# A change to a kernel

A Trainium2 kernel in raw Bass. Each change is traced through the code before it is run; then its result is given, and at the end why.

## The inputs

From the reference program:

~~~python
D_MODEL = 1024
BATCH = 1
SEQ = 512
DEPTH = 1
D_MIX = D_MODEL
HEAD_DIM = 64
N_Q_HEADS = 8
N_KV_HEADS = 2
Q_PER_KV = N_Q_HEADS // N_KV_HEADS
D_ATTN = N_Q_HEADS * HEAD_DIM
D_CONV = D_MIX - D_ATTN
CONV_WIDTH = 31
WINDOW = 128
BLOCK = 128
N_BUCKETS = 32
MAX_EXACT = N_BUCKETS // 2
MAX_DISTANCE = 128
D_FF = int(math.ceil(8 * D_MODEL / 3 / 256) * 256)
EPS = 1e-6
D_Q = N_Q_HEADS * HEAD_DIM
D_KV = N_KV_HEADS * HEAD_DIM
D_IN = D_Q + 2 * D_KV + 2 * D_CONV
A_GROUPS = 4
A_GROUP_DIM = 128
A_WIDTH = A_GROUPS * A_GROUP_DIM
CHUNK = 128
N_HEADS = 4
HEAD_DIM_2 = 128
B_WIDTH = N_HEADS * HEAD_DIM_2
KV_LATENT = 256
ROT_DIM = HEAD_DIM_2 // 4
IDX_HEADS = 4
IDX_DIM = 64
IDX_ROT = IDX_DIM // 4
TOPK_MAX = 256
Q_BLOCK = 128
ROPE_THETA = 500000.0
N_BRANCHES = 2
PEER_HEADS = 8
PEER_KEY_DIM = 256
PEER_HALF = PEER_KEY_DIM // 2
N_KEYS = 128
N_EXPERTS = N_KEYS * N_KEYS
PEER_TOPK = 16
PEER_BLOCK = 128
IN_WIDTH = sum(SPLITS)
_drawn_inputs = setup_inputs
def setup_inputs(seed=0):
    out = dict(first_inputs(seed))
    for name, value in second_inputs(seed + 1).items():
        if name != "x":
            out[name + "_2"] = value
    return out
def setup_inputs(seed=0):
    import zlib
    import numpy as np
    out = dict(_drawn_inputs(seed))
    spreads = {}
    factors = {'conv_ln_b': 3.159,
     'attn_sinks': 7.174,
     'norm1_g_2': 5.615,
     'v_norm_g_2': 25.198,
     'v_norm_b_2': 24.584,
     'spatial_b_2': 2.785,
     'kv_norm_g_2': 8.0,
     'q_norm_g_2': 8.0,
     'k_norm_g_2': 8.0,
     'norm2_g_2': 56.396}
    for name, (base, spread) in spreads.items():
        noise = np.random.default_rng([zlib.crc32(name.encode()), seed]).standard_normal(out[name].shape)
        drawn = base * np.exp(spread * noise) if base else spread * noise
        out[name] = __import__('jax').numpy.asarray(drawn.astype(out[name].dtype))
    for name, factor in factors.items():
        out[name] = (out[name] * factor).astype(out[name].dtype)
    return out
~~~

## The kernel

This version passes the check below. Parts that the changes do not touch are left out, as marked.

~~~python
import math
from contextlib import ExitStack
import numpy as np
import concourse.bass as bass
from concourse import mybir
F32 = mybir.dt.float32
F32R = mybir.dt.float32r
I32 = mybir.dt.int32
U32 = mybir.dt.uint32
ALU = mybir.AluOpType
ACT = mybir.ActivationFunctionType
AX_X = mybir.AxisListType.X
P = 128
T = 512
NT = T // P
D = 1024
KD = D // P
EPS = 1e-6
NEG = -1e30
TAKEN = -3e38
HD = 64
# ... lines 22 to 25 left out
CC = 4
# ... lines 27 to 29 left out
GR = 4
TOPK = min(256, T // 4)
# ... lines 32 to 48 left out
NQ = 4
# ... lines 50 to 58 left out
NGATHER = 4
# ... lines 60 to 63 left out
RING = 2
# ... lines 65 to 90 left out
def block_pair_kernel(nc, A, onehot_rows, inv_freq, out):
    ctx = ExitStack()
    with ctx:
        def sb(name, shape, dt=F32, scope=ctx):
            return scope.enter_context(nc.sbuf_tensor(name, shape, dt))
        sems = {}
        def s(name):
            if name not in sems:
                sems[name] = ctx.enter_context(nc.semaphore(name))
            return sems[name]
# ... lines 101 to 104 left out
        def wait_full(eng, key):
            n = number[key]
            eng.wait_ge(s(f"full{n % 8}"), n // 8 + 1)
            return banks[n % 8]
        def wait_read(eng, key):
            n = number[key]
            eng.wait_ge(s(f"free{n % 8}"), n // 8 + 1)
        def frees(key):
            return s(f"free{number[key] % 8}")
        units = []
        unit_at = {}
        def unit(key, k, n, parts):
            unit_at[key] = len(units)
            units.append((k, n, parts))
# ... lines 119 to 121 left out
        QT = NH * HD // P
# ... lines 123 to 125 left out
        for kv in range(2):
            cols = win[QT][:, :, kv * HD:(kv + 1) * HD]
# ... lines 128 to 135 left out
        for c in range(KF):
            unit(("wg", c), KD, P, [(0, A["w_gate"][c])])
            unit(("wu", c), KD, P, [(0, A["w_up"][c])])
        DOWN = [(0, 8), (8, 16), (16, KF)]
# ... lines 140 to 152 stand in the diff
            unit(("wa", c), 4, 2 * P, [(0, A["w_a_out_2"][c])])
            unit(("wb", c), 4, 2 * P, [(0, A["w_b_out_2"][c])])
        for c in range(KD):
# ... lines 156 to 164 left out
        def heads_of(i, per):
            first = (i // 2) * 2 * per + i % 2
# ... lines 167 to 169 left out
        ident = sb("ident", [P, P])
# ... lines 171 to 174 left out
        hT = sb("hT", [P, KD, T])
        XH = sb("XH", [P, KD, T], F32R)
        XL = sb("XL", [P, KD, T], F32R)
# ... lines 178 to 180 left out
        xn = sb("xn", [P, RING, T])
# ... lines 182 to 188 left out
        vec_col, at = {}, 0
# ... lines 190 to 218 left out
        with ExitStack() as sc:
            ug = sb("ug", [P, GR, T], F32, sc)
            gt = sb("gt", [P, 2 * KD, T], F32, sc)
            vga = sb("vga", [P, 4, T], F32, sc)
            vv = sb("vv", [P, NT, P], F32, sc)
            qkT = sb("qkT", [P, 5, T], F32, sc)
            qiT = sb("qiT", [P, 3, T], F32, sc)
            rl = sb("rl", [P, 2, T], F32, sc)
            pT2 = sb("pT2", [P, NT, 4, P], F32, sc)
            wT = sb("wT", [P, GR, P], F32, sc)
            wukv = sb("wukv", [P, 2, 2 * P], F32, sc)
            gkv = sb("gkv", [P, 2 * P], F32, sc)
            gqk = sb("gqk", [P, 2, P], F32, sc)
            causal = sb("causal", [P, P], F32, sc)
# ... lines 233 to 239 stand in the diff
            m8 = sb("m8", [P, 8], F32, sc)
        pflat = pT2[:, :, :, :].rearrange("p a b c -> p (a b c)")
        gvb = pflat[:, 0:1024].rearrange("p (a n) -> p a n", a=2)
        wsr = pflat[:, 1024:1536].rearrange("p (g n) -> p g n", g=GR)
        bsb = pflat[:, 1536:2048].rearrange("p (g n) -> p g n", g=GR)
# ... lines 245 to 257 stand in the diff
        gidx = sb("gidx", [P, HS], U32, late)
        ggate = sb("ggate", [P, HS], F32, late)
        gdot = sb("gdot", [P, HS], F32, late)
# ... lines 261 to 309 left out
        def _(pe):
            taken = [0]
            def take(*key):
                n = taken[0]
                taken[0] += 1
                number[key] = n
                if n >= 8:
                    pe.wait_ge(s(f"free{n % 8}"), n // 8)
                return banks[n % 8]
            def full(last, *key):
                last.then_inc(s(f"full{number[key] % 8}"), 1)
            def split(out, wh, wl, xh, xl, first, last, begins=False):
                mm = pe.matmul(out, wh, xh, start=first, stop=False)
                if begins:
                    mm.then_inc(s("w_begun"), 1)
                pe.matmul(out, wh, xl, start=False, stop=False)
                return pe.matmul(out, wl, xh, start=False, stop=last)
            def unit_views(key):
                u = unit_at[key]
# ... lines 329 to 341 stand in the diff
            def tile(unit_key, key, tokens=T, **kw):
                out = take(*key)
                full(project(unit_key, out[:, 0:tokens], tokens=tokens, **kw), *key)
# ... lines 345 to 364 left out
            def first_projections():
# ... lines 366 to 371 left out
                wh, wl = unit_views(("v", 0))
# ... lines 373 to 449 left out
            def feed_forward():
# ... lines 451 to 453 left out
                for c in range(KD):
                    out = take("y", 1, c)
                    for j, (k0, k1) in enumerate(DOWN):
                        wh, wl = unit_views(("wd", c, j))
# ... lines 458 to 469 left out
            def turn_back(i):
                t, half = i // 2, i % 2
                out = take("hn", i)
# ... lines 473 to 479 stand in the diff
                    for t in range(NT):
# ... lines 481 to 509 stand in the diff
                    for t in (2 * i, 2 * i + 1):
                        for j in range(2):
                            if i == 0:
                                wait_read(pe, ("cT", j))
# ... lines 514 to 525 stand in the diff
                    out = take("z", t)
                    for g in range(GR):
# ... lines 528 to 576 stand in the diff
                        for c in (2 * u, 2 * u + 1):
                            out = take(name, c)
                            full(project((name, u), out[:, :], col=(c % 2) * P, x0=4 * j,
                                         ready=("branch_lo", 4 * j) if c == 0 else None), name, c)
# ... lines 581 to 626 left out
            def down():
                outs = {}
                for x in range(NEXP):
# ... lines 630 to 632 left out
                    for t in range(NTD):
                        tok = slice(t * P, (t + 1) * P)
                        for half in range(2):
                            cols = slice(half * 512, half * 512 + 512)
                            if x == 0:
                                outs[t, half] = take("y2", t, half)
                            mm = split(outs[t, half][:, :], GH[:, x % NGA, tok], GL[:, x % NGA, tok],
                                       WH[:, u % NW, cols], WL[:, u % NW, cols], x == 0, x == NEXP - 1,
                                       begins=t == half == 0)
# ... lines 642 to 647 left out
            attention()
            conv_tail()
# ... lines 650 to 656 stand in the diff
            up_and_gates()
            down()
        def store(eng):
            eng.wait_ge(s("rows_used"), 2 * HS)
            eng.dma_start(out[0, TD:T, :], h_nat[:, NTD, :]).then_inc(s("stored"), 16)
            for t in range(NTD):
                for half in range(2):
                    wait_read(eng, ("y2", t, half))
# ... lines 665 to 667 left out
        def _(sp):
# ... lines 669 to 693 left out
            def second_inputs():
# ... lines 695 to 701 left out
                sp.dma_start(gqk[:, 0, :], A["q_norm_g_2"].partition_broadcast(P)).then_inc(s("gains_landed"), 16)
                sp.dma_start(gqk[:, 1, :], A["k_norm_g_2"].partition_broadcast(P)).then_inc(s("gains_landed"), 16)
                sp.dma_start(gvb[:, 0, :], A["v_norm_g_2"].partition_broadcast(P)).then_inc(s("gains_landed"), 16)
                sp.dma_start(gvb[:, 1, :], A["v_norm_b_2"].partition_broadcast(P)).then_inc(s("gains_landed"), 16)
                sp.dma_start(bsb[:, :, :], A["spatial_b_2"].partition_broadcast(P)).then_inc(s("gains_landed"), 16)
                sp.dma_start(wsr[:, :, :], A["spatial_w_2"][0].rearrange("g t s -> t g s")).then_inc(s("wsr_landed"), 16)
# ... lines 708 to 710 left out
            def load_weighing(x):
                if x >= NAG:
                    sp.wait_ge(s("ga"), x - NAG + 1)
                sp.wait_ge(s(f"a_out{x % NAC}"), 16 * (x // NAC + 1))
                sp.dma_start(ar[:, x % NAG, :], ad[x]).then_inc(s(f"ag_landed{x % NAG}"), 16)
# ... lines 716 to 722 stand in the diff
                wait_read(sp, ("wa", c))
                wait_read(sp, ("wb", c))
            sp.wait_ge(s("merged"), KD)
            sp.dma_start(skn[:, :, :], A["peer_subkeys_2"][0].rearrange("h a n d -> n (h a) d")).then_inc(
                s("subkeys_landed"), 16)
            for u in range(unit_at[("u", 0)], unit_at[("u", NEXP - 1)] + 1):
                stream(u)
                if u == unit_at[("wq", 4)]:
                    sp.wait_ge(s("x_lo"), 4 * KD)
                    sp.dma_start(gain_row, A["norm2_row"].partition_broadcast(P)).then_inc(s("gain_row_landed"), 16)
# ... lines 733 to 749 left out
        def _(pool):
# ... lines 751 to 796 left out
        def _(act):
            cast = [0]
            arrived = [0] * NR
            def cast_to(key_or_u, ahead=1):
                u1 = key_or_u if type(key_or_u) is int else unit_at[key_or_u] + ahead
                while cast[0] <= min(u1, len(units) - 1):
                    u = cast[0]
                    k, n, parts = units[u]
                    arrived[u % NR] += 16 * len(parts)
                    act.wait_ge(s(f"w_landed{u % NR}"), arrived[u % NR])
                    if u >= NW:
                        act.wait_ge(s("w_begun"), u - NW + 2)
                    act.activation(WH[:, u % NW, 0:k * n], wraw[:, u % NR, 0:k * n], ACT.Copy).then_inc(s("w_hi"), 1)
                    cast[0] += 1
# ... lines 811 to 933 left out
            def root(dst, src, n, signal):
                act.activation(dst, src, ACT.Sqrt, bias=eps[:, 0:1], scale=1.0 / n).then_inc(s(signal), 1)
            def second_projections():
                high_of_norm(2)
                for f in range(2):
# ... lines 939 to 948 stand in the diff
                    act.activation(vga[:, t, 0:256], src[:, 0:256], ACT.Square, accum_out=css[:, t:t + 1])
                    act.activation(qi[:, t, 0:4, :], src[:, 256:512].rearrange("p (h d) -> p h d", h=4), ACT.Copy)
                    act.activation(ck[:, t, :], src[:, 0:256], ACT.Copy).then_inc(frees(("ci", t)), 1)
                wait_read(act, ("ci", NT - 1))
# ... lines 953 to 1015 stand in the diff
                            wait_full(act, ("yb", b - 1))
                        act.activation(pT2[:, kt, :, :].rearrange("p h q -> p (h q)"), src[:, :], ACT.Copy).then_inc(
                            frees(("pT2", b, kt)), 1)
# ... lines 1019 to 1024 stand in the diff
                for c in range(4):
                    act.activation(XH[:, c, :], ug[:, c, :], ACT.Copy).then_inc(s("branch_hi"), 1)
                wait_read(act, ("yb", NT - 1))
                for c in range(4):
                    act.activation(XH[:, 4 + c, :], qkT[:, c, :], ACT.Copy).then_inc(s("branch_hi"), 1)
                cast_to(("wb", 3))
                wait_full(act, ("wb", KD - 1))
                for c in range(KD):
                    act.wait_ge(s("merged"), c + 1)
                    act.activation(XH[:, c, :], y[:, c, :], ACT.Copy).then_inc(s("merged_hi"), 1)
# ... lines 1035 to 1124 left out
            def high_weighed(x):
# ... lines 1126 to 1128 left out
                act.activation(GH[:, x % NGA, :], ga[:, x % 2, :], ACT.Copy).then_inc(s("ga_hi"), 1)
# ... lines 1130 to 1137 left out
            attention()
            conv_tail()
            residual(0, 2, lambda c: ("wo", c))
# ... lines 1141 to 1147 stand in the diff
            up_and_gates()
            down()
        @block.vector
        def _(dve):
            links = [0]
            def link(ins):
                links[0] += 1
                ins.then_inc(s("dve_link"), 1)
                dve.wait_ge(s("dve_link"), links[0])
# ... lines 1157 to 1311 left out
            def angles():
# ... lines 1313 to 1319 left out
                for f in range(2):
# ... lines 1321 to 1327 left out
                    link(dve.tensor_scalar(r, r, quarter * 2 * math.pi, PI_BELOW, ALU.add, ALU.min))
                    dve.tensor_scalar(r, r, -PI_BELOW, None, ALU.max).then_inc(s("angles"), 1)
            def rotate(x, half, at, heads, signal=None):
# ... lines 1331 to 1337 stand in the diff
                link(dve.tensor_tensor(tmp[3], x1, sn, ALU.mult))
                dve.tensor_tensor(x1, tmp[0], tmp[1], ALU.subtract)
                last = dve.tensor_tensor(x2, tmp[2], tmp[3], ALU.add)
                last.then_inc(signal, 1) if signal else link(last)
            def second_projections():
                angles()
                dve.wait_ge(s("gains_landed"), 6 * 16)
                dve.wait_ge(s("c_root"), 1)
                link(dve.reciprocal(crs, crs))
# ... lines 1347 to 1368 stand in the diff
                    wait_read(dve, ("kv", i))
                for t in range(NT):
                    sqs = gt[:, 8 + 2 * t:8 + 2 * t + 2, :].rearrange("p a b -> p (a b)")[:, 0:5 * P].rearrange(
                        "p (h d) -> p h d", h=5)
                    link(dve.tensor_tensor(sqs, qk[:, t, :, :], qk[:, t, :, :], ALU.mult))
                    last = dve.tensor_reduce(kss[:, 5 * t:5 * t + 5], sqs, AX_X, ALU.add)
                last.then_inc(s("k_squares"), 1)
                dve.wait_ge(s("k_root"), 1)
                link(dve.reciprocal(krs, krs))
                for t in range(NT):
                    x = qk[:, t, :, :]
# ... lines 1380 to 1385 stand in the diff
                    z = gt[:, 8 + t, :].rearrange("p (g n) -> p g n", g=GR)
                    dve.tensor_tensor(z, src[:, :].rearrange("p (g n) -> p g n", g=GR), bsb[:, :, :], ALU.add).then_inc(
# ... lines 1388 to 1432 stand in the diff
                    dve.wait_ge(s("branch_hi"), c + 1)
                    dve.tensor_tensor(XL[:, c, :], src, XH[:, c, :].bitcast(F32), ALU.subtract).then_inc(
                        s("branch_lo"), 1)
                for c in range(KD):
                    wait_read(dve, ("gt", c))
                    wait_read(dve, ("gt", KD + c))
                    src = wait_full(dve, ("wa", c))
                    dve.tensor_tensor(y[:, c, :], src[:, :], gt[:, c, :], ALU.mult).then_inc(frees(("wa", c)), 1)
                    src = wait_full(dve, ("wb", c))
                    dve.tensor_tensor(gt[:, KD + c, :], src[:, :], gt[:, KD + c, :], ALU.mult).then_inc(
# ... lines 1443 to 1453 left out
            def best16(src, work, values, indices, made, ranked):
                first, rest, second = {}, {}, {}
# ... lines 1456 to 1650 left out
            def down():
# ... lines 1652 to 1658 left out
                for i in range(2 * NTD):
                    src = wait_full(dve, ("y2", i // 2, i % 2))
                    cols = slice(i % 2 * 512, i % 2 * 512 + 512)
                    dve.tensor_tensor(o_sb[:, i // 2, cols], src[:, :], h_nat[:, i // 2, cols], ALU.add).then_inc(
# ... lines 1663 to 1668 left out
            norm(1, 3, "ffn_pre")
            feed_forward()
# ... lines 1671 to 1677 stand in the diff
            gate_matrices()
            down()
def kernel(**inputs):
# ... lines 1681 to 1685 left out
    def tiles(w, n=P):
        k, cols = w.shape[0] // P, w.shape[1] // n
# ... lines 1688 to 1697 left out
    laid["w_in_2_u"] = tiles(w2[:, 0:512])
# ... lines 1699 to 1721 left out
~~~

## The check

Each version is built for the chip and then run in the instruction-level simulator with its race detector on. The run must end, and the outputs must be finite and agree with the reference within bounds. A version can fail by a data race, a semaphore race, a deadlock, NaN or inf, wrong values, a read of memory that it has not written, or a refusal by the build. The simulator fills memory that was never written with NaN and refuses most reads of bytes that still belong to an earlier tile.

## Change 1, to the kernel above

~~~diff
--- before.py
+++ after.py
@@ -140,13 +140,13 @@
         for c in range(KD):
             for j, (k0, k1) in enumerate(DOWN):
                 unit(("wd", c, j), k1 - k0, P, [(0, A["w_down"][c][:, k0:k1, :])])
-        for c in range(4):
-            unit(("u2", c), KD, P, [(0, A["w_in_2_u"][c])])
         for n, name in ((2, "ci"), (1, "qn"), (0, "vn")):
             for j in range(4):
                 unit((name, j), 2, 512, [(0, A["w_in_2_vqc"][n][:, 2 * j:2 * j + 2, :])])
             if name == "ci":
                 unit(("kw", 0), KD, 68, [(0, A["w_in_2_kw"][0])])
+                for c in range(4):
+                    unit(("u2", c), KD, P, [(0, A["w_in_2_u"][c])])
         for c in range(16):
             unit(("gt", c), KD, P, [(0, A["w_in_2_gates"][c])])
         for c in range(4):
@@ -233,7 +233,8 @@
             ck = sb("ck", [P, NT, 2 * P], F32, sc)
             widx = sb("widx", [P, NT, 4], F32, sc)
             cosin = sb("cosin", [P, 2, NT, NROT], F32, sc)
-            st2 = sb("st2", [P, 96], F32, sc)
+            st2 = sb("st2", [P, 112], F32, sc)
+            isc1 = sb("isc1", [P, 2 * P], F32, sc)
             posi = sb("posi", [P, NT], I32, sc)
             posf = sb("posf", [P, NT], F32, sc)
             invb = sb("invb", [P, NROT], F32, sc)
@@ -245,13 +246,18 @@
         yflat = y[:, :, :].rearrange("p a b -> p (a b)")
         qk = yflat[:, 0:NT * 5 * P].rearrange("p (t h d) -> p t h d", t=NT, h=5)
         qi = yflat[:, NT * 5 * P:NT * 5 * P + NT * 6 * HD].rearrange("p (t h d) -> p t h d", t=NT, h=6)
-        isc, madd = xn[:, 0, :], xn[:, 1, :]
+        xnflat = xn[:, :, :].rearrange("p a n -> p (a n)")
+        isc = [causal[:, :], isc1[:, :], xnflat[:, 0:3 * P], xnflat[:, 3 * P:7 * P]]
+        kwT = rl[0:68, 1, :]
+        vflat = vga[:, :, :].rearrange("p a n -> p (a n)")
+        att = [vflat[:, at:at + 4 * (b + 1) * P].rearrange("p (h n) -> p h n", h=4)
+               for b, at in enumerate((0, 4 * P, 0, 0))]
         cnT = sq
         def rt_angle(f):
             return rt[:, f * P:f * P + NT * NROT]
         css, kss, vsum, vss = st2[:, 0:4], st2[:, 4:24], st2[:, 24:28], st2[:, 28:32]
         crs, krs, vrs, nmean = st2[:, 32:36], st2[:, 36:56], st2[:, 56:60], st2[:, 60:64]
-        amax, ansum, arec = st2[:, 64:68], st2[:, 68:72], st2[:, 72:76]
+        amax, ansum, arec = ([st2[:, at + 16 * b:at + 4 + 16 * b] for b in range(2)] for at in (64, 68, 72))
         vmean = st2[:, 76:80]
         late = ctx.enter_context(ExitStack())
         ac = sb("ac", [P, NAC, TD], F32, late)
@@ -329,13 +335,13 @@
                 k, n, _ = units[u]
                 wait_low(pe, u)
                 return [w[:, u % NW, 0:k * n].rearrange("p (k n) -> p k n", k=k) for w in (WH, WL)]
-            def project(key, out, k0=0, col=0, first=True, last=True, x0=0, ready=None, tokens=T):
+            def project(key, out, k0=0, col=0, cols=P, first=True, last=True, x0=0, ready=None, tokens=T):
                 wh, wl = unit_views(key)
                 n = units[unit_at[key]][0]
                 for k in range(n):
                     if ready:
                         pe.wait_ge(s(ready[0]), ready[1] + k + 1)
-                    mm = split(out, wh[:, k, col:col + P], wl[:, k, col:col + P], XH[:, x0 + k, 0:tokens],
+                    mm = split(out, wh[:, k, col:col + cols], wl[:, k, col:col + cols], XH[:, x0 + k, 0:tokens],
                                XL[:, x0 + k, 0:tokens],
                                first and k == 0, last and k == n - 1, begins=k == 0 and col == 0)
                 return mm
@@ -473,7 +479,7 @@
                 for k in range(4):
                     mm = pe.transpose(out[:, k * P:(k + 1) * P], hT[:, half * 4 + k, t * P:(t + 1) * P], ident[:, :])
                 full(mm, "hn", i)
-            def natural(name, key0):
+            def natural(name, between):
                 outs = [take(name, t) for t in range(NT)]
                 for j in range(4):
                     wh, wl = unit_views((name, j))
@@ -481,29 +487,51 @@
                         tok = slice(t * P, (t + 1) * P)
                         for i in range(2):
                             k = 2 * j + i
+                            if name == "ci" and t == 0:
+                                pe.wait_ge(s("x_lo"), 2 * KD + k + 1)
                             mm = split(outs[t][:, :], XH[:, k, tok], XL[:, k, tok], wh[:, i, :], wl[:, i, :], k == 0,
                                        k == KD - 1, begins=t == i == 0)
                         if j == 3:
                             full(mm, name, t)
-            def second_projections():
-                for c in range(4):
-                    tile(("u2", c), ("u2", c), ready=("x_lo", 2 * KD) if c == 0 else None)
-                natural("ci", 1536)
+                    if j in between:
+                        index_scores(between[j])
+            def u2(c):
+                tile(("u2", c), ("u2", c))
+            def index_keys():
                 out = take("kw", 0)
-                wh, wl = unit_views(("kw", 0))
+                full(project(("kw", 0), out[0:68, :], cols=68), "kw", 0)
+                u2(0)
+                pe.wait_ge(s("kw_copied"), 1)
+                out = take("kwn", 0)
                 for t in range(NT):
-                    for k in range(KD):
-                        mm = split(out[:, t * 68:(t + 1) * 68], XH[:, k, t * P:(t + 1) * P], XL[:, k, t * P:(t + 1) * P],
-                                   wh[:, k, :], wl[:, k, :], k == 0, k == KD - 1, begins=t == k == 0)
-                full(mm, "kw", 0)
-                natural("qn", 1024)
+                    mm = pe.transpose(out[:, t * 68:(t + 1) * 68], kwT[:, t * P:(t + 1) * P], ident[0:68, 0:68])
+                full(mm, "kwn", 0)
+            def index_scores(b):
+                n = (b + 1) * P
+                if b == 1:
+                    for h in range(3):
+                        wait_read(pe, ("iT", h))
+                for h in range(4):
+                    out = take("ix", b, h)
+                    half = slice((h % 2) * HD, (h % 2) * HD + HD)
+                    full(pe.matmul(out[:, 0:n], qiT[half, h // 2, b * P:(b + 1) * P], qiT[half, 2, 0:n], start=True,
+                                   stop=True), "ix", b, h)
+            def index_transposes():
+                pe.wait_ge(s("rotated"), 1)
+                for h in range(3):
+                    out = take("iT", h)
+                    for t in range(NT):
+                        mm = pe.transpose(out[:, t * P:(t + 1) * P],
+                                          qi[:, t, 2 * h:2 * h + 2, :].rearrange("p h d -> p (h d)"), ident[:, :])
+                    full(mm, "iT", h)
+            def latent():
                 pe.wait_ge(s("cn_made"), NT)
                 for j in range(2):
                     out = take("cT", j)
                     for t in range(NT):
                         mm = pe.transpose(out[:, t * P:(t + 1) * P], ck[:, t, j * P:(j + 1) * P], ident[:, :])
                     full(mm, "cT", j)
-                natural("vn", 512)
+            def keys_and_values():
                 pe.wait_ge(s("wukv_landed"), 32)
                 for i in range(2):
                     out = take("kv", i)
@@ -514,12 +542,31 @@
                             mm = pe.matmul(out[:, (t % 2) * 256:(t % 2) * 256 + 256], cnT[:, j, t * P:(t + 1) * P],
                                            wukv[:, j, :], start=j == 0, stop=j == 1)
                     full(mm, "kv", i)
-            def second_transposes():
+            def second_projections():
+                natural("ci", {})
+                index_keys()
+                u2(1)
+                u2(2)
+                index_transposes()
+                latent()
+                u2(3)
+                index_scores(1)
+                keys_and_values()
+                natural("qn", {0: 2, 1: 3})
                 pe.wait_ge(s("spatial_masked"), 1)
                 out = take("wT", 0)
                 for g in range(GR):
                     mm = pe.transpose(out[:, g * P:(g + 1) * P], wsr[:, g, :], ident[:, :])
                 full(mm, "wT", 0)
+                natural("vn", {})
+            def head_transposes():
+                pe.wait_ge(s("rotated"), 2)
+                for h in range(5):
+                    out = take("hT", h)
+                    for t in range(NT):
+                        mm = pe.transpose(out[:, t * P:(t + 1) * P], qk[:, t, h, :], ident[:, :])
+                    full(mm, "hT", h)
+            def spatial():
                 wait_read(pe, ("wT", 0))
                 for t in range(NT):
                     pe.wait_ge(s("v_normed"), t + 1)
@@ -528,49 +575,50 @@
                         mm = pe.matmul(out[:, g * P:(g + 1) * P], vga[:, t, g * P:(g + 1) * P], wT[:, g, :],
                                        start=True, stop=True)
                     full(mm, "z", t)
-                pe.wait_ge(s("rotated"), 2)
-                for h in range(3):
-                    out = take("iT", h)
-                    for t in range(NT):
-                        mm = pe.transpose(out[:, t * P:(t + 1) * P],
-                                          qi[:, t, 2 * h:2 * h + 2, :].rearrange("p h d -> p (h d)"), ident[:, :])
-                    full(mm, "iT", h)
-                for h in range(5):
-                    out = take("hT", h)
-                    for t in range(NT):
-                        mm = pe.transpose(out[:, t * P:(t + 1) * P], qk[:, t, h, :], ident[:, :])
-                    full(mm, "hT", h)
+            def gates(first, end):
+                for c in range(first, end):
+                    tile(("gt", c), ("gt", c))
+            def sparse_scores(b):
+                n = (b + 1) * P
+                if b == 0:
+                    for h in range(5):
+                        wait_read(pe, ("hT", h))
+                for h in range(4):
+                    out = take("at", b, h)
+                    full(pe.matmul(out[:, 0:n], qkT[:, h, b * P:(b + 1) * P], qkT[:, 4, 0:n], start=True, stop=True),
+                         "at", b, h)
+            def sparse_values(b):
+                pe.wait_ge(s("probs2"), b + 1)
+                for kt in range(b + 1):
+                    out = take("pT2", b, kt)
+                    for h in range(4):
+                        mm = pe.transpose(out[:, h * P:(h + 1) * P], att[b][:, h, kt * P:(kt + 1) * P], ident[:, :])
+                    full(mm, "pT2", b, kt)
+                out = take("yb", b)
+                for kt in range(b + 1):
+                    wait_read(pe, ("pT2", b, kt))
+                    mm = pe.matmul(out[:, :], vv[:, kt, :], pT2[:, kt, :, :].rearrange("p h q -> p (h q)"),
+                                   start=kt == 0, stop=kt == b)
+                full(mm, "yb", b)
             def sparse_attention():
-                for b in range(NT):
-                    n = (b + 1) * P
-                    tok = slice(b * P, (b + 1) * P)
-                    if b == 0:
-                        for h in range(3):
-                            wait_read(pe, ("iT", h))
-                        for h in range(5):
-                            wait_read(pe, ("hT", h))
-                    for h in range(4):
-                        out = take("ix", b, h)
-                        half = slice((h % 2) * HD, (h % 2) * HD + HD)
-                        full(pe.matmul(out[:, 0:n], qiT[half, h // 2, tok], qiT[half, 2, 0:n], start=True, stop=True),
-                             "ix", b, h)
-                    for h in range(4):
-                        out = take("at", b, h)
-                        full(pe.matmul(out[:, 0:n], qkT[:, h, tok], qkT[:, 4, 0:n], start=True, stop=True), "at", b, h)
-                    for c in range(4):
-                        tile(("gt", 4 * b + c), ("gt", 4 * b + c))
-                    pe.wait_ge(s("probs2"), b + 1)
-                    for kt in range(b + 1):
-                        out = take("pT2", b, kt)
-                        for h in range(4):
-                            mm = pe.transpose(out[:, h * P:(h + 1) * P], vga[:, h, kt * P:(kt + 1) * P], ident[:, :])
-                        full(mm, "pT2", b, kt)
-                    out = take("yb", b)
-                    for kt in range(b + 1):
-                        wait_read(pe, ("pT2", b, kt))
-                        mm = pe.matmul(out[:, :], vv[:, kt, :], pT2[:, kt, :, :].rearrange("p h q -> p (h q)"),
-                                       start=kt == 0, stop=kt == b)
-                    full(mm, "yb", b)
+                head_transposes()
+                gates(0, 1)
+                spatial()
+                gates(1, 4)
+                sparse_scores(0)
+                gates(4, 5)
+                sparse_scores(1)
+                gates(5, 6)
+                sparse_values(0)
+                gates(6, 7)
+                sparse_values(1)
+                gates(7, 10)
+                sparse_scores(2)
+                gates(10, 12)
+                sparse_values(2)
+                sparse_scores(3)
+                gates(12, 16)
+                sparse_values(3)
             def merge_and_out():
                 for u in range(KD // 2):
                     for j, name in enumerate(("wa", "wb")):
@@ -650,7 +698,6 @@
             mix_out()
             feed_forward()
             second_projections()
-            second_transposes()
             sparse_attention()
             merge_and_out()
             choose_experts()
@@ -716,7 +763,7 @@
                 sp.dma_start(gr[:, x % NAG, :], gd[x]).then_inc(
                     s(f"ag_landed{x % NAG}"), 16)
             for u in range(6, unit_at[("u", 0)]):
-                if u == unit_at[("u2", 0)] + 2:
+                if u == unit_at[("ci", 0)] + 2:
                     second_inputs()
                 stream(u)
             for c in range(KD):
@@ -939,10 +986,6 @@
                     act.wait_ge(s("angles"), f + 1)
                     act.activation(cosin[:, f, :, :].rearrange("p t n -> p (t n)"), rt_angle(f), ACT.Sin).then_inc(
                         s("trig"), 1)
-                for c in range(4):
-                    cast_to(("u2", c))
-                    src = wait_full(act, ("u2", c))
-                    act.activation(ug[:, c, :], src[:, :], ACT.Gelu_apprx_tanh).then_inc(frees(("u2", c)), 1)
                 cast_to(("ci", 3))
                 for t in range(NT):
                     src = wait_full(act, ("ci", t))
@@ -953,63 +996,84 @@
                 root(crs, css, 256, "c_root")
                 cast_to(("kw", 0))
                 src = wait_full(act, ("kw", 0))
+                act.activation(kwT[:, :], src[0:68, :], ACT.Copy).then_inc(s("kw_copied"), 1)
+                def u2(c):
+                    cast_to(("u2", c))
+                    src = wait_full(act, ("u2", c))
+                    act.activation(ug[:, c, :], src[:, :], ACT.Gelu_apprx_tanh).then_inc(frees(("u2", c)), 1)
+                def index_relu(b):
+                    n = (b + 1) * P
+                    for h in range(4):
+                        src = wait_full(act, ("ix", b, h))
+                        if b > 1 or h >= 2:
+                            act.wait_ge(s("index_added"), 4 * (b - 1) + h - 1)
+                        act.activation(rl[:, h % 2, 0:n], src[:, 0:n], ACT.Relu, scale=HD ** -0.5).then_inc(
+                            frees(("ix", b, h)), 1)
+                u2(0)
+                src = wait_full(act, ("kwn", 0))
                 kw = src[:, 0:NT * 68].rearrange("p (t n) -> p t n", t=NT)
                 act.activation(qi[:, :, 4, :], kw[:, :, 0:64], ACT.Copy)
-                act.activation(widx[:, :, :], kw[:, :, 64:68], ACT.Copy, scale=0.5).then_inc(frees(("kw", 0)), 1)
+                act.activation(widx[:, :, :], kw[:, :, 64:68], ACT.Copy, scale=0.5).then_inc(frees(("kwn", 0)), 1)
+                u2(1)
+                u2(2)
+                for h in range(3):
+                    src = wait_full(act, ("iT", h))
+                    act.activation(qiT[:, h, :], src[:, :], ACT.Copy).then_inc(frees(("iT", h)), 1)
+                for j in range(2):
+                    src = wait_full(act, ("cT", j))
+                    act.activation(cnT[:, j, :], src[:, :], ACT.Copy).then_inc(frees(("cT", j)), 1)
+                u2(3)
+                index_relu(1)
+                cast_to(("qn", 0))
+                for i in range(2):
+                    src = wait_full(act, ("kv", i))
+                    kv = src[:, :].rearrange("p (t j n) -> p t j n", t=2, j=2)
+                    act.activation(qk[:, 2 * i:2 * i + 2, 4, :], kv[:, :, 0, :], ACT.Copy)
+                    act.activation(vv[:, 2 * i:2 * i + 2, :], kv[:, :, 1, :], ACT.Copy).then_inc(frees(("kv", i)), 1)
+                index_relu(2)
+                cast_to(("qn", 1))
+                index_relu(3)
                 cast_to(("qn", 3))
                 for t in range(NT):
                     src = wait_full(act, ("qn", t))
                     act.activation(qk[:, t, 0:4, :], src[:, :].rearrange("p (h d) -> p h d", h=4), ACT.Copy).then_inc(
                         frees(("qn", t)), 1)
-                for j in range(2):
-                    src = wait_full(act, ("cT", j))
-                    act.activation(cnT[:, j, :], src[:, :], ACT.Copy).then_inc(frees(("cT", j)), 1)
+                src = wait_full(act, ("wT", 0))
+                act.activation(wT[:, :, :], src[:, :].rearrange("p (g n) -> p g n", g=GR), ACT.Copy).then_inc(
+                    frees(("wT", 0)), 1)
+                cast_to(("vn", 1))
+                act.wait_ge(s("k_squares"), 1)
+                root(krs, kss, P, "k_root")
                 cast_to(("vn", 3))
                 act.wait_ge(s("rotated"), 1)
                 for t in range(NT):
                     src = wait_full(act, ("vn", t))
                     act.activation(vga[:, t, :], src[:, :], ACT.Gelu_apprx_tanh, accum_out=vsum[:, t:t + 1]).then_inc(
                         frees(("vn", t)), 1)
-                for i in range(2):
-                    src = wait_full(act, ("kv", i))
-                    kv = src[:, :].rearrange("p (t j n) -> p t j n", t=2, j=2)
-                    act.activation(qk[:, 2 * i:2 * i + 2, 4, :], kv[:, :, 0, :], ACT.Copy)
-                    act.activation(vv[:, 2 * i:2 * i + 2, :], kv[:, :, 1, :], ACT.Copy).then_inc(frees(("kv", i)), 1)
                 act.wait_ge(s("v_mean"), 1)
+                act.wait_ge(s("index_added"), 12)
                 for t in range(NT):
                     act_link(act.activation(rl[:, t % 2, :], vga[:, t, :], ACT.Square, bias=nmean[:, t:t + 1],
                                             accum_out=vss[:, t:t + 1]))
                 root(vrs, vss, T, "v_root")
-                act.wait_ge(s("k_squares"), 1)
-                root(krs, kss, P, "k_root")
-            def second_transposes():
-                src = wait_full(act, ("wT", 0))
-                act.activation(wT[:, :, :], src[:, :].rearrange("p (g n) -> p g n", g=GR), ACT.Copy).then_inc(
-                    frees(("wT", 0)), 1)
-                for h in range(3):
-                    src = wait_full(act, ("iT", h))
-                    act.activation(qiT[:, h, :], src[:, :], ACT.Copy).then_inc(frees(("iT", h)), 1)
+            def sparse_attention():
                 for h in range(5):
                     src = wait_full(act, ("hT", h))
                     act.activation(qkT[:, h, :], src[:, :], ACT.Copy).then_inc(frees(("hT", h)), 1)
-            def sparse_attention():
-                for b in range(NT):
-                    n = (b + 1) * P
-                    for h in range(4):
-                        src = wait_full(act, ("ix", b, h))
-                        if 4 * b + h >= 2:
-                            act.wait_ge(s("index_added"), 4 * b + h - 1)
-                        act.activation(rl[:, h % 2, 0:n], src[:, 0:n], ACT.Relu, scale=HD ** -0.5).then_inc(
-                            frees(("ix", b, h)), 1)
-                    for c in range(4 * b, 4 * b + 4):
+                def gates(first, end):
+                    for c in range(first, end):
                         cast_to(("gt", c))
                         src = wait_full(act, ("gt", c))
+                        if c >= 8:
+                            act.wait_ge(s("gated_u"), NT)
                         act.activation(gt[:, c, :], src[:, :], ACT.Sigmoid).then_inc(frees(("gt", c)), 1)
+                def exps(b):
                     act.wait_ge(s("amax"), b + 1)
                     for h in range(4):
-                        last = act.activation(vga[:, h, 0:n], vga[:, h, 0:n], ACT.Exp, bias=amax[:, h:h + 1],
-                                              accum_out=ansum[:, h:h + 1])
+                        last = act.activation(att[b][:, h, :], att[b][:, h, :], ACT.Exp, bias=amax[b % 2][:, h:h + 1],
+                                              accum_out=ansum[b % 2][:, h:h + 1])
                     last.then_inc(s("exps2"), 1)
+                def values(b):
                     for kt in range(b + 1):
                         src = wait_full(act, ("pT2", b, kt))
                         if kt == 0 and b:
@@ -1019,6 +1083,21 @@
                     src = wait_full(act, ("yb", b))
                     act.activation(qkT[:, 0:4, b * P:(b + 1) * P], src[:, :].rearrange("p (h q) -> p h q", h=4),
                                    ACT.Copy).then_inc(frees(("yb", b)), 1)
+                gates(0, 5)
+                exps(0)
+                exps(1)
+                gates(5, 6)
+                values(0)
+                gates(6, 7)
+                values(1)
+                gates(7, 11)
+                exps(2)
+                gates(11, 12)
+                values(2)
+                gates(12, 13)
+                exps(3)
+                gates(13, 16)
+                values(3)
             def merge_and_out():
                 wait_full(act, ("gt", 2 * KD - 1))
                 act.wait_ge(s("gated_u"), NT)
@@ -1141,7 +1220,6 @@
             feed_forward()
             residual(1, 4, lambda c: ("wd", c, 2))
             second_projections()
-            second_transposes()
             sparse_attention()
             merge_and_out()
             choose_experts()
@@ -1331,7 +1409,7 @@
                 x1, x2 = x[:, :, 0:heads, 0:half], x[:, :, 0:heads, half:2 * half]
                 c, sn = (cosin[:, f, :, at:at + half].unsqueeze(2).to_broadcast([P, NT, heads, half]) for f in range(2))
                 n = NT * heads * half
-                tmp = [vga[:, j, 0:n].rearrange("p (t h d) -> p t h d", t=NT, h=heads) for j in range(4)]
+                tmp = [gt[:, 12 + j, 0:n].rearrange("p (t h d) -> p t h d", t=NT, h=heads) for j in range(4)]
                 dve.tensor_tensor(tmp[0], x1, c, ALU.mult)
                 dve.tensor_tensor(tmp[1], x2, sn, ALU.mult)
                 dve.tensor_tensor(tmp[2], x2, c, ALU.mult)
@@ -1347,22 +1425,33 @@
                 for t in range(NT):
                     dve.scalar_tensor_tensor(out=ck[:, t, :], in0=ck[:, t, :], scalar=crs[:, t:t + 1], in1=gkv[:, :],
                                              op0=ALU.mult, op1=ALU.mult).then_inc(s("cn_made"), 1)
-                wait_read(dve, ("kw", 0))
+                wait_read(dve, ("kwn", 0))
                 dve.wait_ge(s("trig"), 2)
                 rotate(qi, 8, 16, 5)
                 dve.tensor_copy(qi[:, :, 5, :], qi[:, :, 4, :]).then_inc(s("rotated"), 1)
-            def second_norms():
-                for t in range(NT):
-                    wait_read(dve, ("vn", t))
-                link(dve.tensor_scalar(vmean, vsum, 1.0 / T, None, ALU.mult))
-                dve.tensor_scalar(nmean, vmean, -1.0, None, ALU.mult).then_inc(s("v_mean"), 1)
-                dve.wait_ge(s("v_root"), 1)
-                link(dve.reciprocal(vrs, vrs))
-                for t in range(NT):
-                    v = vga[:, t, :]
-                    link(dve.tensor_scalar(v, v, vmean[:, t:t + 1], vrs[:, t:t + 1], ALU.subtract, ALU.mult))
-                    link(dve.tensor_tensor(v, v, gvb[:, 0, :], ALU.mult))
-                    dve.tensor_tensor(v, v, gvb[:, 1, :], ALU.add).then_inc(s("v_normed"), 1)
+            def index_sums(b):
+                n = (b + 1) * P
+                sc = isc[b]
+                for h in range(4):
+                    wait_read(dve, ("ix", b, h))
+                    w = widx[:, b, h:h + 1]
+                    if h == 0:
+                        add = dve.tensor_scalar(sc, rl[:, 0, 0:n], w, None, ALU.mult)
+                    else:
+                        dve.wait_ge(s("index_added"), 4 * (b - 1) + h)
+                        add = dve.scalar_tensor_tensor(out=sc, in0=rl[:, h % 2, 0:n], scalar=w, in1=sc,
+                                                       op0=ALU.mult, op1=ALU.add)
+                    add.then_inc(s("index_added"), 1)
+                dve.wait_ge(s("index_added"), 4 * b)
+                dve.wait_ge(s("causal_made"), 2)
+                link(dve.tensor_tensor(sc[:, b * P:n], sc[:, b * P:n], causal[:, :], ALU.add))
+            def select(b):
+                sc = isc[b]
+                for _ in range(TOPK // 8):
+                    link(dve.max(m8[:, :], sc))
+                    link(dve.match_replace(out=sc, in_to_replace=m8[:, :], in_values=sc, imm_value=TAKEN))
+                link(dve.tensor_scalar(sc, sc, TAKEN / 2, NEG, ALU.is_gt, ALU.mult))
+            def head_norms():
                 for t in range(NT):
                     wait_read(dve, ("qn", t))
                 for i in range(2):
@@ -1380,6 +1469,20 @@
                     link(dve.tensor_tensor(x, x, krs[:, 5 * t:5 * t + 5].unsqueeze(2).to_broadcast([P, 5, P]), ALU.mult))
                     dve.tensor_tensor(x[:, 0:4, :], x[:, 0:4, :], gqk[:, 0:1, :].to_broadcast([P, 4, P]), ALU.mult)
                     link(dve.tensor_tensor(x[:, 4, :], x[:, 4, :], gqk[:, 1, :], ALU.mult))
+                rotate(qk, 16, 0, 5, s("rotated"))
+            def value_norms():
+                for t in range(NT):
+                    wait_read(dve, ("vn", t))
+                link(dve.tensor_scalar(vmean, vsum, 1.0 / T, None, ALU.mult))
+                dve.tensor_scalar(nmean, vmean, -1.0, None, ALU.mult).then_inc(s("v_mean"), 1)
+                dve.wait_ge(s("v_root"), 1)
+                link(dve.reciprocal(vrs, vrs))
+                for t in range(NT):
+                    v = vga[:, t, :]
+                    link(dve.tensor_scalar(v, v, vmean[:, t:t + 1], vrs[:, t:t + 1], ALU.subtract, ALU.mult))
+                    link(dve.tensor_tensor(v, v, gvb[:, 0, :], ALU.mult))
+                    dve.tensor_tensor(v, v, gvb[:, 1, :], ALU.add).then_inc(s("v_normed"), 1)
+            def spatial_gating():
                 for t in range(NT):
                     src = wait_full(dve, ("z", t))
                     tok = slice(t * P, (t + 1) * P)
@@ -1388,45 +1491,48 @@
                         frees(("z", t)), 1)
                     wait_read(dve, ("z", t))
                     dve.tensor_tensor(ug[:, :, tok], ug[:, :, tok], z, ALU.mult).then_inc(s("gated_u"), 1)
-                dve.wait_ge(s("gated_u"), NT)
-                rotate(qk, 16, 0, 5, s("rotated"))
+            def sparse_logits(b):
+                n = (b + 1) * P
+                if b < 2:
+                    dve.wait_ge(s("causal_made"), 2)
+                if b == 0:
+                    for t in range(NT):
+                        wait_full(dve, ("z", t))
+                if b >= 2:
+                    for kt in range(b):
+                        wait_full(dve, ("pT2", b - 1, kt))
+                for h in range(4):
+                    src = wait_full(dve, ("at", b, h))
+                    dve.scalar_tensor_tensor(out=att[b][:, h, :], in0=src[:, 0:n], scalar=P ** -0.5,
+                                             in1=isc[b], op0=ALU.mult, op1=ALU.add).then_inc(
+                                                 frees(("at", b, h)), 1)
+                for h in range(4):
+                    wait_read(dve, ("at", b, h))
+                link(dve.tensor_reduce(amax[b % 2], att[b], AX_X, ALU.max))
+                dve.tensor_scalar(amax[b % 2], amax[b % 2], -1.0, None, ALU.mult).then_inc(s("amax"), 1)
+            def sparse_probs(b):
+                dve.wait_ge(s("exps2"), b + 1)
+                link(dve.reciprocal(arec[b % 2], ansum[b % 2]))
+                dve.tensor_tensor(att[b], att[b], arec[b % 2].unsqueeze(2).to_broadcast([P, 4, (b + 1) * P]),
+                                  ALU.mult).then_inc(s("probs2"), 1)
             def sparse_attention():
-                for b in range(NT):
-                    n = (b + 1) * P
-                    sc = isc[:, 0:n]
-                    for h in range(4):
-                        wait_read(dve, ("ix", b, h))
-                        w = widx[:, b, h:h + 1]
-                        if h == 0:
-                            add = dve.tensor_scalar(sc, rl[:, 0, 0:n], w, None, ALU.mult)
-                        else:
-                            dve.wait_ge(s("index_added"), 4 * b + h)
-                            add = dve.scalar_tensor_tensor(out=sc, in0=rl[:, h % 2, 0:n], scalar=w, in1=sc,
-                                                           op0=ALU.mult, op1=ALU.add)
-                        add.then_inc(s("index_added"), 1)
-                    dve.wait_ge(s("index_added"), 4 * b + 4)
-                    if b == 0:
-                        dve.wait_ge(s("causal_made"), 2)
-                        link(dve.tensor_copy(madd[:, 0:n], causal[:, :]))
-                    else:
-                        link(dve.tensor_tensor(sc[:, b * P:n], sc[:, b * P:n], causal[:, :], ALU.add))
-                        for _ in range(TOPK // 8):
-                            link(dve.max(m8[:, :], sc))
-                            link(dve.match_replace(out=sc, in_to_replace=m8[:, :], in_values=sc, imm_value=TAKEN))
-                        link(dve.tensor_scalar(madd[:, 0:n], sc, TAKEN / 2, NEG, ALU.is_gt, ALU.mult))
-                    for h in range(4):
-                        src = wait_full(dve, ("at", b, h))
-                        dve.scalar_tensor_tensor(out=vga[:, h, 0:n], in0=src[:, 0:n], scalar=P ** -0.5,
-                                                 in1=madd[:, 0:n], op0=ALU.mult, op1=ALU.add).then_inc(
-                                                     frees(("at", b, h)), 1)
-                    for h in range(4):
-                        wait_read(dve, ("at", b, h))
-                    link(dve.tensor_reduce(amax, vga[:, :, 0:n], AX_X, ALU.max))
-                    dve.tensor_scalar(amax, amax, -1.0, None, ALU.mult).then_inc(s("amax"), 1)
-                    dve.wait_ge(s("exps2"), b + 1)
-                    link(dve.reciprocal(arec, ansum))
-                    dve.tensor_tensor(vga[:, :, 0:n], vga[:, :, 0:n], arec.unsqueeze(2).to_broadcast([P, 4, n]),
-                                      ALU.mult).then_inc(s("probs2"), 1)
+                index_sums(1)
+                index_sums(2)
+                index_sums(3)
+                select(1)
+                head_norms()
+                value_norms()
+                select(2)
+                spatial_gating()
+                sparse_logits(0)
+                sparse_logits(1)
+                sparse_probs(0)
+                sparse_probs(1)
+                select(3)
+                sparse_logits(2)
+                sparse_probs(2)
+                sparse_logits(3)
+                sparse_probs(3)
             def merge_and_out():
                 for c in range(KD):
                     src = ug[:, c, :] if c < 4 else qkT[:, c - 4, :]
@@ -1671,7 +1777,6 @@
             residual(1, 4, "ffn_post")
             norm(2, 5, "norm1")
             second_projections()
-            second_norms()
             sparse_attention()
             merge_and_out()
             choose_experts()
~~~

### Trace

1. The diff, in order.
- Units: `u2` 0..3 move from before `ci` to after `kw`.
- Tensors: `st2` 96 to 112 columns and new `isc1` [P, 256]. There are new views `isc` (causal, isc1, xn), `kwT` (`rl[0:68, 1]`) and `att` (vga), and two sets of `amax`/`ansum`/`arec`.
- `project` gains `cols`.
- PE: `natural` takes `between`. `kw` is made transposed, then turned into a new bank key `kwn`. Index scores 1..3, iT and cT move earlier, and scores for block 0 go. Gates are interleaved.
- SP: `second_inputs` moves to `ci` + 2.
- ACT: `kw_copied` is new, `frees(("kw", 0))` becomes `frees(("kwn", 0))`, and the later work is reordered.
- DVE: rotate scratch moves to `gt[12..15]`. Sums, selection, norms, logits and probabilities are split and reordered.

2. Units. PE consumes ci 0..3, kw, u2 0..3, qn, vn, gt, and the unit list has the order ci, kw, u2, qn, vn, gt. `begins` fires once per unit: `t == i == 0` in `natural`, and `k == 0 and col == 0` in `project`. ACT casts follow the same order with one unit ahead. The order closes.

3. Is the XL readiness wait lost with u2's `ready`? `natural("ci")` at t = 0 waits `x_lo >= 2*KD + k + 1` for k = 0..7, and later matmuls follow on PE. It closes. SP's trigger was the first unit of this phase plus 2 and still is.

4. Shapes. `project(("kw", 0), out[0:68, :], cols=68)` has stationary `wh[:, k, 0:68]` and moving XH of 512 columns, so the output is 68 x 512 fp32 in one bank. The transposes read `kwT[:, t*128:...]` of 68 partitions with `ident[0:68, 0:68]` and write 128 x 68 four times, 272 columns. ACT reads `src[0:68, :]` from PSUM and writes SBUF from partition 0. These are legal.
`st2`: the b = 1 sets occupy 80:84, 84:88 and 88:92, clear of `vmean` 76:80 and inside 112. `isc[2]` is xn columns 0:384 and `isc[3]` is 384:896, inside RING*T = 1024. `att[0]` is 0:512 and `att[1]` 512:1536, disjoint. Growth is 1088 bytes per partition; the total cannot be formed.

5. `kwT` shares `rl` with the Relu outputs. ACT writes it, PE waits `kw_copied >= 1` and reads, then signals full `kwn`. ACT waits for that before any `index_relu`. The overwrite of slot 1 is ordered.

6. Bank accounting for `kw`. The ring is strict: `take` number n waits `free{n % 8} >= n // 8`, so every use of a bank must give exactly one increment before the use eight later. Who gives `kw`'s? ACT's only consumer is now
`act.activation(kwT[:, :], src[0:68, :], ACT.Copy).then_inc(s("kw_copied"), 1)`.
That increments `kw_copied`, not `free`. The old increment was rewritten to `frees(("kwn", 0))`, and DVE has only `wait_read(dve, ("kwn", 0))`. `s(name)` gives a separate semaphore per name, so `kw_copied` is no alias of a free semaphore.

7. Following the count. Let kw have number n. Then u2(0) = n+1, kwn = n+2, u2(1) = n+3, u2(2) = n+4, iT = n+5..n+7 and `take("cT", 0)` = n+8. Take n = 8q + r as the pattern: bank r has q increments from its earlier uses, since each earlier use gives one. `cT` 0 waits `free{r} >= q + 1`. The missing one is kw's, and no later user of bank r can supply it, as every one is taken after this point on PE's own stream. PE stops in `latent()` before the first cT transpose.

8. Do the others wait on it? ACT goes through the iT copies and then `wait_full(act, ("cT", 0))`, which PE never signals. DVE, after `rotate(qi, ...)` and `rotated`, enters `index_sums(1)` and waits on a read of `ix` 1,0, which PE takes later still. SP's stream waits on consumers behind them. The circle is closed on every schedule.

9. Is there a second circle further on? `natural("qn", {0: 2, 1: 3})` takes qn 0..3 as N..N+3 and holds them open until j = 3. After j = 0, `index_scores(2)` takes N+4..N+7. After j = 1, `index_scores(3)` takes N+8, the bank of qn 0, and waits for its free. ACT frees qn 0 only after `wait_full(act, ("qn", 0))`, which `if j == 3: full(mm, name, t)` signals after this take. So PE would wait on its own later instruction even if kw's free were present. Four held banks plus eight scores exceed eight banks.

10. Could a race come before step 7? Between ci and cT 0 the new accesses, beside those of `kwT` in step 5, include these:
- `gt[12..15]` by DVE alone for rotate scratch, 4*5*8 = 160 columns; gate Sigmoids come far later on ACT.
- `qi[..., 4]` and `widx` by ACT, then the free of kwn, on which DVE waits before rotating; the ACT copies of qi 0..3 precede on the same engine's stream, and the kwn increment follows them.
- PE's iT transposes wait `rotated >= 1`, set by the copy after the linked rotation.
- `qiT` written by ACT after full iT.

The squares that ACT writes in `vga` no longer meet the rotate scratch there. None of these gives an unordered pair.

11. Later places, briefly. `rotate(qk)` needs 4*5*16 = 320 columns of gt 12..15, and ACT's gates with c >= 8 wait `gated_u >= NT`, which DVE raises after the rotation. `att[0]` over vga waits for all z to be full, so `spatial` has read the values. `index_added` starts at b = 1 with base 4*(b-1): ACT at b = 1, h = 2 waits 1, and DVE at h = 1 waits 1, which are consistent. `isc[0]` is the causal mask, and `causal` stays unwritten afterwards.

12. Weighing. Two circular waits are found, both certain. The first met is `take("cT", 0)` waiting for the free increment that the `kw` read no longer gives; the second is qn's held banks under `index_scores(3)`. Neither depends on data or timing, and no race or illegal operand was found before them. The forecast is a deadlock.

Verdict before the run: it deadlocks (chance of passing: 3 in 100).

### Result

The version deadlocked.

~~~text
DeadlockException: Deadlock detected!
simulate(): machine quiescent with 24 timeline(s) still parked — deadlock:
  core 0 I-11753: parked on SemWait { wait: SyncWait { sync_type: semaphore, id: 115, ant_name: Some("w_lo"), wait_mode: sem_ge_imm, wait_value: Some(103), wait_reg: None }, receive_overhead_ns: 0 }
  core 0 I-13583: parked on SemWait { wait: SyncWait { sync_type: semaphore, id: 178, ant_name: Some("w_hi"), wait_mode: sem_ge_imm, wait_value: Some(103), wait_reg: None }, receive_overhead_ns: 8 }
  core 0 I-15761: parked on SemWait { wait: SyncWait { sync_type: semaphore, id: 109, ant_name: Some("full4"), wait_mode: sem_ge_imm, wait_value: Some(18), wait_reg: None }, receive_overhead_ns: 8 }
  core 0 I-18820: parked on SemWait { wait: SyncWait { sync_type: semaphore, id: 123, ant_name: Some("free7"), wait_mode: sem_ge_imm, wait_value: Some(18), wait_reg: None }, receive_overhead_ns: 7 }
  core 0 I-3091: parked on SemWait { wait: SyncWait { sync_type: semaphore, id: 120, ant_name: Some("free4"), wait_mode: sem_ge_imm, wait_value: Some(17), wait_reg: None }, receive_overhead_ns: 29 }
[cut]
~~~

## Trying a fix

Steps 6 to 8 found it. PE's `free4 >= 17` is the take of number 140, `("cT", 0)`, lacking the increment of `kw`, number 132; ACT's `full4 >= 18` awaits 140, DVE's `free7 >= 18` awaits 143, `("ix", 1, 0)`. The message is cut. Step 9's circle is mended too.

~~~diff
--- before.py
+++ after.py
@@ -502,5 +502,5 @@
                 full(project(("kw", 0), out[0:68, :], cols=68), "kw", 0)
                 u2(0)
-                pe.wait_ge(s("kw_copied"), 1)
+                wait_read(pe, ("kw", 0))
                 out = take("kwn", 0)
                 for t in range(NT):
@@ -553,5 +553,5 @@
                 index_scores(1)
                 keys_and_values()
-                natural("qn", {0: 2, 1: 3})
+                natural("qn", {0: 2, 3: 3})
                 pe.wait_ge(s("spatial_masked"), 1)
                 out = take("wT", 0)
@@ -997,5 +997,5 @@
                 cast_to(("kw", 0))
                 src = wait_full(act, ("kw", 0))
-                act.activation(kwT[:, :], src[0:68, :], ACT.Copy).then_inc(s("kw_copied"), 1)
+                act.activation(kwT[:, :], src[0:68, :], ACT.Copy).then_inc(frees(("kw", 0)), 1)
                 def u2(c):
                     cast_to(("u2", c))
@@ -1032,6 +1032,4 @@
                     act.activation(vv[:, 2 * i:2 * i + 2, :], kv[:, :, 1, :], ACT.Copy).then_inc(frees(("kv", i)), 1)
                 index_relu(2)
-                cast_to(("qn", 1))
-                index_relu(3)
                 cast_to(("qn", 3))
                 for t in range(NT):
@@ -1039,4 +1037,5 @@
                     act.activation(qk[:, t, 0:4, :], src[:, :].rearrange("p (h d) -> p h d", h=4), ACT.Copy).then_inc(
                         frees(("qn", t)), 1)
+                index_relu(3)
                 src = wait_full(act, ("wT", 0))
                 act.activation(wT[:, :, :], src[:, :].rearrange("p (g n) -> p g n", g=GR), ACT.Copy).then_inc(
~~~

The copy into `kwT` now frees bank 4 and itself tells PE that `kwT` is ready. `index_scores(3)` follows the last `qn` unit, so its takes 157 to 160 wait only for the `qn` copies, which ACT now makes before `index_relu(3)`. The casts of `qn` no longer wait for those scores. The later takes, through 220, find their frees in order. The remaining risk lies in left-out lines and in numerical or race faults that the stop hid. Chance of passing: 82 in 100.

The patched version passed the check.

The run reached its end with outputs within bounds, so the two repairs together cure the circular waits; the patched version was not run on a chip. It does not prove either repair alone: the second circle never showed, and rests on the count in step 9. The order of the takes, and so of the banks, is unchanged. Given up is the issue of block 3's scores between the `qn` units; block 2's stay there.

## Why change 1 failed

The rule is the kernel's own bank ring: each use of a bank owes one `free` increment before its reuse eight takes later. Before the change, the `widx` copy ended the reads of `kw` and gave that increment. A bank held open in a group also cannot be retaken before the group closes.

A chip would hang as well: the wait can never be met, and the Trainium skill's page on debugging hangs lists unsatisfiable semaphore waits as a cause.

The trace in hindsight. Steps 6 and 7 decided it, and the result confirms their count. Step 8 agrees with the parked ACT and DVE waits; its remark on SP's stream rested on left-out lines.

Step 9's second circle was never reached, so no run shows it alone. The count supports it: block 3's first take falls on the bank of `qn` 0 before `qn` is full.

To carry over. When a read of a ring-managed PSUM bank gets a new completion semaphore, or a bank key is split in two, check that each take is still followed by its one `free` increment from the engine that reads the bank last. When takes are interleaved into a group whose banks stay open, count them up to the eighth.
